# A change to a kernel

A Trainium2 kernel in Tile for eight cores. Each change is traced through the code before it is run; then its result is given, and at the end why.

## The reference

~~~python
import math
import jax, jax.numpy as jnp
from jax import lax
import numpy as np
D_MODEL = 1024
BATCH = 1
SEQ = 1024
DEPTH = 1
HEAD_DIM = 64
N_ATTN_HEADS = 8
ATTN_WIDTH = N_ATTN_HEADS * HEAD_DIM
LRU_WIDTH = D_MODEL - ATTN_WIDTH
N_LRU_BLOCKS = 8
LRU_BLOCK = LRU_WIDTH // N_LRU_BLOCKS
MIX_WIDTH = ATTN_WIDTH + LRU_WIDTH
IN_WIDTH = 3 * ATTN_WIDTH + 2 * LRU_WIDTH
CONV_WIDTH = 4
LRU_C = 8.0
D_FF = 4 * D_MODEL
BLOCK_Q = 128
EPS = 1e-6
kernel_name = 'hymba_style_rglru_stickbreaking_block'
def rms_norm(x, g):
    xf = x.astype(jnp.float32)
    y = xf * lax.rsqrt(jnp.mean(xf * xf, axis=-1, keepdims=True) + EPS)
    return (y * g.astype(jnp.float32)).astype(x.dtype)
def causal_depthwise_conv(u, w, b):
    S = u.shape[1]
    up = jnp.pad(u, ((0, 0), (CONV_WIDTH - 1, 0), (0, 0)))
    out = b
    for k in range(CONV_WIDTH):
        out = out + up[:, k:k + S] * w[k]
    return out
def _linear_rec_combine(left, right):
    a1, b1 = left
    a2, b2 = right
    return a1 * a2, a2 * b1 + b2
def rg_lru(u, w_rg, b_rg, w_ig, b_ig, lam):
    B, S, _ = u.shape
    ub = u.reshape(B, S, N_LRU_BLOCKS, LRU_BLOCK)
    r = jax.nn.sigmoid(jnp.einsum('bsnc,ncd->bsnd', ub, w_rg) + b_rg.reshape(N_LRU_BLOCKS, LRU_BLOCK))
    i = jax.nn.sigmoid(jnp.einsum('bsnc,ncd->bsnd', ub, w_ig) + b_ig.reshape(N_LRU_BLOCKS, LRU_BLOCK))
    r = r.reshape(B, S, LRU_WIDTH).astype(jnp.float32)
    i = i.reshape(B, S, LRU_WIDTH).astype(jnp.float32)
    log_a = -LRU_C * r * jax.nn.softplus(-lam.astype(jnp.float32))
    a = jnp.exp(log_a)
    mult = jnp.sqrt(-jnp.expm1(2.0 * log_a))
    bterm = mult * (i * u.astype(jnp.float32))
    _, h = lax.associative_scan(_linear_rec_combine, (a, bterm), axis=1)
    return h.astype(u.dtype)
def stick_breaking_attention(q, k, v):
    S = q.shape[1]
    scale = 1.0 / math.sqrt(HEAD_DIM)
    qf = q.astype(jnp.float32)
    kf = k.astype(jnp.float32)
    vf = v.astype(jnp.float32)
    outs = []
    for blk in range(S // BLOCK_Q):
        q0 = blk * BLOCK_Q
        end = q0 + BLOCK_Q
        z = jnp.einsum('bqhd,bkhd->bhqk', qf[:, q0:end], kf[:, :end]) * scale
        qpos = q0 + jnp.arange(BLOCK_Q)[:, None]
        kpos = jnp.arange(end)[None, :]
        mask = kpos < qpos
        log_one_minus = jnp.where(mask, jax.nn.log_sigmoid(-z), 0.0)
        suffix = lax.cumsum(log_one_minus, axis=3, reverse=True) - log_one_minus
        log_w = jax.nn.log_sigmoid(z) + suffix
        w = jnp.where(mask, jnp.exp(log_w), 0.0)
        outs.append(jnp.einsum('bhqk,bkhd->bqhd', w, vf[:, :end]))
    return jnp.concatenate(outs, axis=1).astype(v.dtype)
def hybrid_mixer(h, w_in, conv_w, conv_b, w_rg, b_rg, w_ig, b_ig, lam, q_norm_g, k_norm_g, w_out):
    B, S, _ = h.shape
    proj = h @ w_in
    q, k, v, xl, gl = jnp.split(proj, [ATTN_WIDTH, 2 * ATTN_WIDTH, 3 * ATTN_WIDTH, 3 * ATTN_WIDTH + LRU_WIDTH], axis=-1)
    q = rms_norm(q.reshape(B, S, N_ATTN_HEADS, HEAD_DIM), q_norm_g)
    k = rms_norm(k.reshape(B, S, N_ATTN_HEADS, HEAD_DIM), k_norm_g)
    v = v.reshape(B, S, N_ATTN_HEADS, HEAD_DIM)
    attn = stick_breaking_attention(q, k, v).reshape(B, S, ATTN_WIDTH)
    xl = causal_depthwise_conv(xl, conv_w, conv_b)
    lru = rg_lru(xl, w_rg, b_rg, w_ig, b_ig, lam) * jax.nn.gelu(gl)
    return jnp.concatenate([attn, lru], axis=-1) @ w_out
def sq_relu_mlp(h, w_up, w_down):
    return jnp.square(jax.nn.relu(h @ w_up)) @ w_down
def setup_float32(seed: int = 0) -> dict:
    key = jax.random.key(0)
    ks = jax.random.split(key, 17)
    f32 = jnp.float32
    nrm = lambda kk, shape, s: jax.random.normal(kk, shape, f32) * s
    a0 = jax.random.uniform(ks[10], (DEPTH, LRU_WIDTH), f32, minval=0.9, maxval=0.999)
    return {
        'x': jax.random.normal(ks[0], (BATCH, SEQ, D_MODEL), f32),
        'norm1_g': 1.0 + nrm(ks[1], (DEPTH, D_MODEL), 0.02),
        'w_in': nrm(ks[2], (DEPTH, D_MODEL, IN_WIDTH), D_MODEL ** -0.5),
        'conv_w': nrm(ks[3], (DEPTH, CONV_WIDTH, LRU_WIDTH), CONV_WIDTH ** -0.5),
        'conv_b': nrm(ks[4], (DEPTH, LRU_WIDTH), 0.01),
        'w_rg': nrm(ks[5], (DEPTH, N_LRU_BLOCKS, LRU_BLOCK, LRU_BLOCK), LRU_BLOCK ** -0.5),
        'b_rg': nrm(ks[6], (DEPTH, LRU_WIDTH), 0.01),
        'w_ig': nrm(ks[7], (DEPTH, N_LRU_BLOCKS, LRU_BLOCK, LRU_BLOCK), LRU_BLOCK ** -0.5),
        'b_ig': nrm(ks[8], (DEPTH, LRU_WIDTH), 0.01),
        'lru_lambda': jnp.log(a0) - jnp.log1p(-a0),
        'q_norm_g': 1.0 + nrm(ks[11], (DEPTH, HEAD_DIM), 0.02),
        'k_norm_g': 1.0 + nrm(ks[12], (DEPTH, HEAD_DIM), 0.02),
        'w_out': nrm(ks[13], (DEPTH, MIX_WIDTH, D_MODEL), MIX_WIDTH ** -0.5),
        'norm2_g': 1.0 + nrm(ks[14], (DEPTH, D_MODEL), 0.02),
        'w_up': nrm(ks[15], (DEPTH, D_MODEL, D_FF), D_MODEL ** -0.5),
        'w_down': nrm(ks[16], (DEPTH, D_FF, D_MODEL), D_FF ** -0.5),
    }
def reference_float32(x, norm1_g, w_in, conv_w, conv_b, w_rg, b_rg, w_ig, b_ig, lru_lambda, q_norm_g, k_norm_g, w_out, norm2_g, w_up, w_down):
    for l in range(DEPTH):
        h = rms_norm(x, norm1_g[l])
        x = x + hybrid_mixer(h, w_in[l], conv_w[l], conv_b[l], w_rg[l], b_rg[l], w_ig[l], b_ig[l],
                             lru_lambda[l], q_norm_g[l], k_norm_g[l], w_out[l])
        h = rms_norm(x, norm2_g[l])
        x = x + sq_relu_mlp(h, w_up[l], w_down[l])
    return x
_drawn_inputs = setup_float32
def setup_float32(seed=0):
    import zlib
    import numpy as np
    out = dict(_drawn_inputs(seed))
    spreads = {}
    factors = {'norm1_g': 4.154,
     'conv_b': 5.414,
     'b_rg': 33.672,
     'b_ig': 31.594,
     'q_norm_g': 8.0,
     'k_norm_g': 8.0,
     'norm2_g': 9.248}
    for name, (base, spread) in spreads.items():
        noise = np.random.default_rng([zlib.crc32(name.encode()), seed]).standard_normal(out[name].shape)
        drawn = base * np.exp(spread * noise) if base else spread * noise
        out[name] = __import__('jax').numpy.asarray(drawn.astype(out[name].dtype))
    for name, factor in factors.items():
        out[name] = (out[name] * factor).astype(out[name].dtype)
    return out
def setup_inputs():
    return {k: jnp.asarray(v).astype(jnp.bfloat16) for k, v in setup_float32(0).items()}
def reference(**inputs):
    out = reference_float32(**{k: v.astype(jnp.float32) for k, v in inputs.items()})
    return jax.tree.map(lambda v: v.astype(jnp.bfloat16), out)
~~~

## The kernel

This version passes the check below.

~~~python
from contextlib import ExitStack
import concourse.bass as bass
import concourse.tile as tile
from concourse import replica_groups as rg
from concourse import mybir
F32 = mybir.dt.float32
BF16 = mybir.dt.bfloat16
ALU = mybir.AluOpType
ACT = mybir.ActivationFunctionType
AX = mybir.AxisListType
_N_CORES = 8
EPS = 1e-6
ALL = ("core_a", "core_b", "hbm")
def input_shard_spec():
    return {
        "conv_w": (None, None, ALL),
        "conv_b": (None, ALL),
        "b_rg": (None, ALL),
        "b_ig": (None, ALL),
        "lru_lambda": (None, ALL),
        "w_rg": (None, ALL, None, None),
        "w_ig": (None, ALL, None, None),
        "w_out": (None, None, "hbm"),
        "w_up": (None, None, "hbm"),
        "w_down": (None, "hbm", None),
    }
def rev(ap):
    a = [list(d) for d in ap.ap]
    step, num = a[-1]
    a[-1] = [-step, num]
    return bass.AP(tensor=ap.tensor, offset=ap.offset + step * (num - 1), ap=a)
def kernel(tc, ins, outs):
    nc = tc.nc
    out = outs[0][0]
    x = ins["x"][0]
    w_in = ins["w_in"][0]
    w_out = ins["w_out"][0]
    w_up = ins["w_up"][0]
    w_down = ins["w_down"][0]
    V, S, G, T, Y = nc.vector, nc.scalar, nc.gpsimd, nc.tensor, nc.sync
    with ExitStack() as es:
        cst = es.enter_context(tc.sbuf_pool(name="cst", bufs=1))
        l1 = es.enter_context(tc.sbuf_pool(name="l1", bufs=1))
        wk = es.enter_context(tc.sbuf_pool(name="wk", bufs=2))
        sm = es.enter_context(tc.sbuf_pool(name="sm", bufs=2))
        ps = es.enter_context(tc.psum_pool(name="ps", bufs=2))
        pid_y = Y.partition_id()
        es.enter_context(tc.manual_schedule())
        S.preload_act_table_set("sigmoid_and_others")
        hT = [[cst.tile([128, 8, 64, 4], BF16, name=f"hT{c}{b}") for b in range(2)] for c in range(2)]
        mixr = [cst.tile([128, 8, 128], BF16, name=f"mixr{c}") for c in range(2)]
        wz = l1.tile([128, 512], BF16, tag="fin", name="wz")
        V.memset(wz[:], 0.0)
        ident = cst.tile([128, 128], BF16, name="ident")
        mask = cst.tile([128, 128], BF16, name="mask")
        G.memset(ident[:], 1.0)
        G.memset(mask[:], 0.0)
        G.affine_select(out=ident[:], in_=ident[:], pattern=[[-1, 128]], compare_op=ALU.is_equal, fill=0.0, base=0, channel_multiplier=1)
        G.affine_select(out=mask[:], in_=mask[:], pattern=[[-1, 128]], compare_op=ALU.is_gt, fill=-1e30, base=0, channel_multiplier=1)
        mhalf = cst.tile([128, 4], F32, name="mhalf")
        V.memset(mhalf[:], -0.5)
        Ib = []
        for b in range(2):
            t = cst.tile([128, 1025], F32, name=f"I{b}")
            V.memset(t[:, 1024:1025], 1.0)
            Ib.append(t)
        X = [cst.tile([128, 259], BF16, name=f"X{c}") for c in range(2)]
        V.memset(X[0][64:128, 0:3], 0.0)
        wrg = cst.tile([128, 128], BF16, name="wrg")
        wig = cst.tile([128, 128], BF16, name="wig")
        V.memset(wrg[:], 0.0)
        V.memset(wig[:], 0.0)
        xown = l1.tile([128, 1024], BF16, tag="x2b", name="xown")
        for c in range(2):
            Y.dma_start(out=xown[c * 64:(c + 1) * 64, :], in_=x[bass.ds(pid_y * 64 + c * 512, 64), :])
        prow1 = cst.tile([8, 128], BF16, name="prow1")
        Y.dma_start(out=prow1[:], in_=ins["norm1_g"][0].rearrange("(r c) -> r c", c=128))
        win = cst.tile([128, 8, 5, 64], BF16, name="win")
        w_in_v = w_in.rearrange("(k p) c -> p k c", p=128)
        for j in (3, 4, 0, 1, 2):
            Y.dma_start(out=win[:, :, j, :], in_=w_in_v[:, :, bass.ds(pid_y * 64 + j * 512, 64)])
        def dup(ap):
            r = ap.shape[0]
            return ap.unsqueeze(1).to_broadcast([r, 2, 64])
        prow = cst.tile([18, 128], BF16, name="prow")
        def prd(a, b):
            return prow[a:b, :].rearrange("r (h c) -> r h c", h=2)
        for r, nm in ((12, "conv_b"), (13, "b_rg"), (14, "b_ig"), (15, "lru_lambda"), (16, "q_norm_g"), (17, "k_norm_g")):
            G.dma_start(out=prd(r, r + 1), in_=dup(ins[nm][:, :]))
        Y.dma_start(out=prd(8, 12), in_=dup(ins["conv_w"][0]))
        own = (pid_y % 2) * 512
        half = [own, 512 - own]
        for e in range(2):
            Y.dma_start(out=prow[4 * e:4 * e + 4, :], in_=ins["norm2_g"][0, bass.ds(half[e], 512)].rearrange("(r c) -> r c", c=128))
        for t, nm in ((wrg, "w_rg"), (wig, "w_ig")):
            for h in range(2):
                Y.dma_start(out=t[h * 64:(h + 1) * 64, h * 64:(h + 1) * 64], in_=ins[nm][0, 0])
        res = [[t[:].rearrange("p r t k -> p r (t k)") for t in hc] for hc in hT]
        x2s = [[cst.tile([128, 256], BF16, name=f"x2s{c}{q}") for q in range(2)] for c in range(2)]
        dns = [cst.tile([128, 512], BF16, name=f"dns{c}") for c in range(2)]
        shared = [t[:] for t in hT[0] + hT[1] + mixr + x2s[0] + x2s[1] + dns]
        cc = es.enter_context(tc.collective(replica_groups=[list(range(8))], shared_outs=shared, sems=16))
        sems = list(cc.sems)
        def warm(n, nm, tag="z"):
            t = ps.tile([128, 512], F32, tag=tag, name=nm)
            for _ in range(n):
                T.matmul(t[:], lhsT=wz[:, 0:128], rhs=wz[:], start=True, stop=True)
        warm(8, "warm0")
        ss = cst.tile([128, 4], F32, name="ss")
        jk = [sm.tile([128, 512], BF16, tag="sq", name=f"jk{b}") for b in range(2)]
        S.activation(jk[0][:], xown[:, 0:512], ACT.Square, accum_out=ss[:, 0:1])
        V.scalar_tensor_tensor(out=jk[1][:], in0=xown[:, 512:1024], scalar=1.0, in1=xown[:, 512:1024], op0=ALU.mult, op1=ALU.mult, accum_out=ss[:, 1:2])
        V.tensor_tensor(out=ss[:, 2:3], in0=ss[:, 0:1], in1=ss[:, 1:2], op=ALU.add)
        V.tensor_scalar(out=ss[:, 2:3], in0=ss[:, 2:3], scalar1=1.0 / 1024, scalar2=EPS, op0=ALU.mult, op1=ALU.add)
        G.tensor_tensor(out=ss[:, 3:4], in0=ss[:, 2:3], in1=mhalf[:, 0:1], op=ALU.pow)
        dg = cst.tile([128, 128], BF16, name="dg")
        V.tensor_scalar(out=dg[:], in0=ident[:], scalar1=ss[:, 3:4], scalar2=None, op0=ALU.mult)
        hown = l1.tile([128, 2, 2, 64, 4], BF16, tag="h2", name="hown")
        hps = [ps.tile([128, 4, 2, 64], F32, tag="mm", bufs=3, name=f"hps{b}") for b in range(2)]
        for k in range(8):
            T.matmul(hps[k // 4][:, k % 4].rearrange("p c t -> p (c t)"), lhsT=xown[:, k * 128:(k + 1) * 128], rhs=dg[:], start=True, stop=True)
        pp1_ps = ps.tile([128, 8], BF16, tag="ms", bufs=1, name="pp1_ps")
        T.transpose(pp1_ps[:], prow1[:], ident[0:8, 0:8])
        warm(4, "warm1")
        pp_ps = ps.tile([128, 18], BF16, tag="ms", bufs=1, name="pp_ps")
        T.transpose(pp_ps[:], prow[:], ident[0:18, 0:18])
        warm(4, "warm2")
        for c in range(2):
            for b in range(2):
                if c == 0:
                    V.tensor_copy(out=hown[:, c, b, :, 0:2], in_=hps[b][:, 0:2, c, :].rearrange("p k t -> p t k"))
                    S.copy(hown[:, c, b, :, 2:4], hps[b][:, 2:4, c, :].rearrange("p k t -> p t k"))
                elif b == 0:
                    V.tensor_copy(out=hown[:, c, b], in_=hps[b][:, :, c, :].rearrange("p k t -> p t k"))
                else:
                    S.copy(hown[:, c, b], hps[b][:, :, c, :].rearrange("p k t -> p t k"))
                inc = cc.remote_dma_broadcast_einops(hT[c][b][:].rearrange("p r t k -> p r (t k)"), hown[:, c, b].rearrange("p t k -> p (t k)"), remote_sem=sems[[0, 12, 1, 13][2 * c + b]], repeat="R p f -> S p R f")
                cc.wait_inc(sems[[0, 12, 1, 13][2 * c + b]], inc, acquire=[hT[c][b][:]])
        scr2 = cst.tile([128, 4], F32, name="scr2")
        scr3 = cst.tile([1, 4], BF16, name="scr3")
        scr = cst.tile([1, 8], BF16, name="scr")
        xo = [cst.tile([128, 512], BF16, name=f"xo{c}") for c in range(2)]
        wo = cst.tile([128, 8, 512], BF16, name="wo")
        wu = cst.tile([128, 8, 2048], BF16, name="wu")
        wd = cst.tile([128, 16, 1024], BF16, name="wd")
        def load_wu(n, *es):
            for e in es or range(2):
                Y.dma_start(out=wu[:, 4 * e:4 * e + 4, n * 512:(n + 1) * 512], in_=w_up[bass.ds(half[e], 512), n * 512:(n + 1) * 512].rearrange("(k p) f -> p k f", p=128))
        def load_wd(e, q):
            Y.dma_start(out=wd[:, 8 * q:8 * q + 8, e * 512:(e + 1) * 512], in_=w_down[q * 1024:(q + 1) * 1024, bass.ds(half[e], 512)].rearrange("(m p) d -> p m d", p=128))
        def late_weights():
            Y.dma_start(out=scr2[64:65, 0:1], in_=carry[64:65, 1:2])
            load_wu(2, 1)
        def last_weights():
            Y.dma_start(out=scr3[:], in_=live["h2", 0][0:1, 0, 0:4])
            load_wu(3)
            for e in (1, 0):
                for q in range(2):
                    load_wd(e, q)
        pp1 = cst.tile([128, 8], F32, name="pp1")
        V.tensor_copy(out=pp1[:], in_=pp1_ps[:])
        for k in range(8):
            V.tensor_scalar(out=win[:, k], in0=win[:, k], scalar1=pp1[:, k:k + 1], scalar2=None, op0=ALU.mult)
        pp = cst.tile([128, 18], F32, name="pp")
        V.tensor_copy(out=pp[:], in_=pp_ps[:])
        gqk = cst.tile([128, 1], F32, name="gqk")
        bh = cst.tile([128, 2], F32, name="bh")
        dcv = cst.tile([128, 4, 128], BF16, name="dcv")
        sp2 = cst.tile([128, 1], F32, name="sp2")
        def params():
            V.tensor_tensor(out=gqk[:], in0=pp[:, 16:17], in1=pp[:, 17:18], op=ALU.mult)
            V.tensor_scalar(out=bh[:], in0=pp[:, 13:15], scalar1=0.5, scalar2=None, op0=ALU.mult)
            for k in range(4):
                V.tensor_scalar(out=dcv[:, k, :], in0=ident[:], scalar1=pp[:, 8 + k:9 + k], scalar2=None, op0=ALU.mult)
            S.activation(sp2[:], pp[:, 15:16], ACT.Softplus, scale=-1.0)
            S.preload_act_table_set("sigmoid_and_others")
            V.tensor_scalar(out=sp2[:], in0=sp2[:], scalar1=2.0, scalar2=None, op0=ALU.mult)
        vt = cst.tile([128, 8, 64], BF16, name="vt")
        qT = cst.tile([64, 1024], BF16, name="qT")
        kT = cst.tile([64, 1024], BF16, name="kT")
        mix = [cst.tile([128, 4, 2, 128], BF16, name=f"mix{c}") for c in range(2)]
        gls = [cst.tile([128, 256], BF16, name=f"gl{c}") for c in range(2)]
        carry = cst.tile([128, 4], F32, name="carry")
        live = {}
        def xg_mm(c, k0=0, k1=8):
            if k0 == 0:
                live["xg", c] = ps.tile([128, 512], F32, tag="mm", bufs=3, name=f"xg{c}")
            xg = live["xg", c]
            for k in range(k0, k1):
                T.matmul(xg[:], lhsT=win[:, k, 3:5, :].rearrange("p j c -> p (j c)"), rhs=hT[c][k // 4][:].rearrange("p r t k -> p (r t) k")[:, :, k % 4], start=(k == 0), stop=(k == 7))
        def xg_ev(c):
            Xc, xg = X[c], live["xg", c]
            if c == 1:
                S.copy(Xc[0:64, 0:259], xg[0:64, 253:512])
            else:
                V.tensor_copy(out=Xc[0:64, 0:259], in_=xg[0:64, 253:512])
                V.tensor_copy(out=X[1][64:128, 0:3], in_=xg[0:64, 509:512])
        def xg_ev2(c):
            S.copy(X[c][64:128, 3:259], live["xg", c][0:64, 0:256])
        def gl_ev(c):
            xg = live["xg", c]
            S.copy(gls[c][0:64, :], xg[64:128, 256:512])
            S.copy(gls[c][64:128, :], xg[64:128, 0:256])
        def qkv_mm(c, h, *tiles):
            i = 4 * c + 2 * h
            if ("pj", c, h) not in live:
                live["pj", c, h] = ps.tile([128, 2, 256], F32, tag="mm", bufs=3, name=f"pj{i}")
            pj = live["pj", c, h]
            for a in tiles or range(2):
                for k in range(8):
                    T.matmul(pj[:, a, 0:192], lhsT=hT[c][k // 4][:].rearrange("p r t k -> p (r t) k")[:, 128 * (2 * h + a):128 * (2 * h + a + 1), k % 4], rhs=win[:, k, 0:3, :].rearrange("p j c -> p (j c)"), start=(k == 0), stop=(k == 7))
        def qkv_sq(c, h):
            i = 4 * c + 2 * h
            pj = live["pj", c, h]
            sq = sm.tile([128, 2, 128], F32, tag="sq", name=f"sq{i}")
            S.activation(sq[:], pj[:, :, 0:128], ACT.Square)
            live["sq", c, h] = sq
        def qkv_v(c, h):
            i = 4 * c + 2 * h
            S.copy(vt[:, i:i + 2, :], live["pj", c, h][:, :, 128:192])
        def qkv_st(c, h):
            i = 4 * c + 2 * h
            st = sm.tile([128, 2, 4], F32, tag="st", name=f"st{i}")
            V.tensor_reduce(out=st[:, 0, :], in_=live["sq", c, h][:].rearrange("p a (j b) -> p (a j) b", j=2), axis=AX.X, op=ALU.add)
            V.tensor_scalar(out=st[:, 0, :], in0=st[:, 0, :], scalar1=64.0 * EPS, scalar2=None, op0=ALU.add)
            live["st", c, h] = st
        def qkv_pow(c, h):
            st = live["st", c, h]
            G.tensor_tensor(out=st[:, 1, :], in0=st[:, 0, :], in1=mhalf[:], op=ALU.pow)
        def qk_n(c, h):
            i = 4 * c + 2 * h
            pj, st = live["pj", c, h], live["st", c, h]
            qk = sm.tile([128, 2, 2, 64], BF16, tag="qk", name=f"qk{i}")
            V.tensor_tensor(out=qk[:], in0=pj[:, :, 0:128].rearrange("p a (j b) -> p a j b", j=2), in1=st[:, 1, :].rearrange("p (a j) -> p a j", a=2).unsqueeze(3).to_broadcast([128, 2, 2, 64]), op=ALU.mult)
            live["qk", c, h] = qk
        def qk_t(c, h):
            i = 4 * c + 2 * h
            qk = live["qk", c, h]
            qkT = ps.tile([128, 2, 128], BF16, tag="ms", bufs=1, name=f"qkT{i}")
            live["qkT", c, h] = qkT
            for a in range(2):
                T.transpose(qkT[:, a, :], qk[:, a].rearrange("p j b -> p (j b)"), ident[:])
            V.tensor_scalar(out=qT[:, i * 128:(i + 2) * 128], in0=qkT[0:64].rearrange("p a t -> p (a t)"), scalar1=gqk[0:64, :], scalar2=None, op0=ALU.mult)
        def k_ev(c, h):
            i = 4 * c + 2 * h
            qkT = live["qkT", c, h]
            S.copy(kT[:, i * 128:(i + 2) * 128], qkT[64:128].rearrange("p a t -> p (a t)"))
        def Z(i):
            n = (i + 1) * 128
            s = wk.tile([128, 1024], F32, tag="s", name=f"s{i}")
            for k0 in range(0, n, 512):
                m = min(512, n - k0)
                z = ps.tile([128, 512], F32, tag="z", name=f"z{i}_{k0}")
                last = k0 + m == n
                T.matmul(z[:, 0:m], lhsT=qT[:, i * 128:(i + 1) * 128], rhs=kT[:, k0:k0 + m], start=True, stop=not last)
                if last:
                    T.matmul(z[:, m - 128:m], lhsT=ident[:], rhs=mask[:], start=False, stop=True)
                live["z", i, k0] = z
            live["s", i] = s
        def SG(i):
            n = (i + 1) * 128
            for k0 in range(0, n, 512):
                m = min(512, n - k0)
                S.activation(live["s", i][:, k0:k0 + m], live["z", i, k0][:, 0:m], ACT.Sigmoid, scale=-8.0)
        def SC(i, eng=G):
            SCN(i)
            SUB(i, eng)
        def SCN(i):
            n = (i + 1) * 128
            o = 1024 - n
            I = Ib[i % 2]
            sr = rev(live["s", i][:, 0:n])
            V.tensor_tensor_scan(out=rev(I[:, o:1024]), data0=sr, data1=sr, initial=1.0, op0=ALU.mult, op1=ALU.min)
        def SUB(i, eng=G):
            n = (i + 1) * 128
            o = 1024 - n
            I = Ib[i % 2]
            w = wk.tile([128, 1024], BF16, tag="w", name=f"w{i}")
            eng.tensor_tensor(out=w[:, 0:n], in0=I[:, o + 1:1025], in1=I[:, o:1024], op=ALU.subtract)
            live["w", i] = w
        def W(i):
            w = live["w", i]
            tp = ps.tile([128, 8, 128], BF16, tag="tp", name=f"wtp{i}")
            for k in range(i + 1):
                T.transpose(tp[:, k, :], w[:, k * 128:(k + 1) * 128], ident[:])
            live["wtp", i] = tp
        def WE(i, eng=None):
            tp = live["wtp", i]
            wT = wk.tile([128, 8, 128], BF16, tag="wT", name=f"wT{i}")
            if eng is V:
                V.tensor_copy(out=wT[:, 0:i + 1], in_=tp[:, 0:i + 1])
            else:
                S.copy(wT[:, 0:i + 1], tp[:, 0:i + 1])
            live["wT", i] = wT
        def PV(i):
            wT, j = live["wT", i], i % 2
            if j == 0:
                live["po", i // 2] = ps.tile([64, 2, 128], F32, tag="ms", bufs=1, name=f"po{i}")
            po = live["po", i // 2]
            for k in range(i + 1):
                T.matmul(po[:, j, :], lhsT=vt[:, k, :], rhs=wT[:, k, :], start=(k == 0), stop=(k == i))
        def MX(g):
            S.copy(mix[g // 2][0:64, 2 * (g % 2):2 * (g % 2) + 2, :, :], live["po", g][:].unsqueeze(2).to_broadcast([64, 2, 2, 128]))
        def lt(nm, c, dt=F32):
            t = l1.tile([128, 256], dt, tag=nm, name=f"{nm}{c}")
            live[nm, c] = t
            return t
        def lru_u(c):
            gl, Xc = gls[c][:], X[c]
            u_ps = ps.tile([128, 256], F32, tag="z", name=f"u_ps{c}")
            for k in range(4):
                T.matmul(u_ps[:], lhsT=dcv[:, k, :], rhs=Xc[:, k:k + 256], start=(k == 0), stop=(k == 3))
            u = lt("u", c, BF16)
            S.activation(u[:], u_ps[:], ACT.Identity, bias=pp[:, 12:13])
        def lru_g2(c):
            gl = gls[c][:]
            g2 = lt("g2", c)
            S.activation(g2[:], gl, ACT.Square, scale=0.044715 ** 0.5)
        def lru_g2v(c):
            gl, g2 = gls[c][:], live["g2", c]
            V.scalar_tensor_tensor(out=g2[:], in0=g2[:], scalar=1.0, in1=gl, op0=ALU.add, op1=ALU.mult)
        def lru_g(c):
            u = live["u", c]
            ri = ps.tile([128, 2, 256], F32, tag="z", name=f"ri{c}")
            T.matmul(ri[:, 0, :], lhsT=wrg[:], rhs=u[:], start=True, stop=True)
            T.matmul(ri[:, 1, :], lhsT=wig[:], rhs=u[:], start=True, stop=True)
            live["ri", c] = ri
        def lru_r(c):
            ri = live["ri", c]
            S.activation(lt("tr", c)[:], ri[:, 0, :], ACT.Tanh, bias=bh[:, 0:1], scale=0.5)
            S.activation(lt("ti", c)[:], ri[:, 1, :], ACT.Tanh, bias=bh[:, 1:2], scale=0.5)
        def lru_t(c):
            S.activation(lt("th", c)[:], live["tr", c][:], ACT.Tanh, bias=sp2[:], scale=sp2[:])
        def lru_tg(c):
            tg = lt("tg", c)
            S.activation(tg[:], live["g2", c][:], ACT.Tanh, scale=(2.0 / 3.141592653589793) ** 0.5)
        def lru_v(c):
            b, u = lt("b", c), live["u", c]
            if c == 0:
                G.tensor_tensor(out=b[:], in0=live["ti", c][:], in1=u[:], op=ALU.mult)
                G.tensor_tensor(out=b[:], in0=b[:], in1=u[:], op=ALU.add)
            else:
                V.scalar_tensor_tensor(out=b[:], in0=live["ti", c][:], scalar=1.0, in1=u[:], op0=ALU.add, op1=ALU.mult)
        def lru_d(c):
            d, r = lt("d", c), lt("rc", c)
            V.tensor_scalar(out=d[:], in0=live["th", c][:], scalar1=1.0, scalar2=None, op0=ALU.add)
            V.reciprocal(out=r[:], in_=d[:])
        def lru_br(c):
            b = live["b", c]
            G.tensor_tensor(out=b[:], in0=b[:], in1=live["rc", c][:], op=ALU.mult)
        def lru_a(c):
            G.tensor_scalar(out=lt("a", c)[:], in0=live["rc", c][:], scalar1=2.0, scalar2=-1.0, op0=ALU.mult, op1=ALU.add)
        def lru_vg(c):
            tg = live["tg", c]
            V.scalar_tensor_tensor(out=tg[:], in0=tg[:], scalar=1.0, in1=gls[c][:], op0=ALU.add, op1=ALU.mult)
        def lru_e(c):
            S.preload_act_table_set("sqrt_and_others")
            S.activation(lt("sqt", c)[:], live["th", c][:], ACT.Sqrt)
        def tanh_set():
            S.preload_act_table_set("sigmoid_and_others")
        def lru_h(c):
            a, b, sq, tg = live["a", c], live["b", c], live["sqt", c], live["tg", c]
            V.scalar_tensor_tensor(out=b[:], in0=b[:], scalar=0.5, in1=sq[:], op0=ALU.mult, op1=ALU.mult)
            h = lt("h", c)
            init = 0.0 if c == 0 else carry[64:128, 1:2]
            V.tensor_tensor_scan(out=h[64:128, :], data0=a[64:128, :], data1=b[64:128, :], initial=init, op0=ALU.mult, op1=ALU.add)
            V.tensor_copy(out=carry[0:64, 0:1], in_=h[64:128, 255:256])
            for q in range(2):
                sl = slice(64 * (1 - q), 64 * (1 - q) + 64)
                if q == 1:
                    V.tensor_tensor_scan(out=h[sl, :], data0=a[sl, :], data1=b[sl, :], initial=carry[0:64, 0:1], op0=ALU.mult, op1=ALU.add)
                    if c == 0:
                        V.tensor_copy(out=carry[64:128, 1:2], in_=h[0:64, 255:256])
                for e in range(2):
                    (G if q == 0 else V).tensor_tensor(out=mix[c][64:128, 2 * q:2 * q + 2, e, :], in0=h[sl, :].rearrange("p (a b) -> p a b", a=2), in1=tg[sl, :].rearrange("p (a b) -> p a b", a=2), op=ALU.mult)
        def send(peer, sem, dst, src, acquire):
            for arm in tc.SwitchCoreId(engines=(mybir.EngineType.Pool,), n=128):
                r = arm.logical % 8
                phys = [rg.logical_to_physical_core_id(arm.logical - r + q) for q in range(8)]
                mask = lambda q: rg.get_dma_mask_from_physical(phys[q], phys[peer(q)])
                pa = rg.PhysicalAddress.from_phys(phys[peer(r)])
                cc.remote_dma(dst(r), src, remote_sem=sem, pid=pa.pnc, routing_id=pa.rid, dma_engine_mask=mask(r))
                n = sum(bin(mask(q)).count("1") for q in range(8) if peer(q) == r)
                if n:
                    cc.wait_inc(sem, n, acquire=[acquire])
        def sibling(r):
            return r ^ 1
        def a2a(c):
            inc = cc.remote_dma_broadcast_einops(mixr[c][:], mix[c][:].rearrange("p a b t -> p (a b t)"), remote_sem=sems[2 + c], rearrange="R p (S t) -> S p R t")
            cc.wait_inc(sems[2 + c], inc, acquire=[mixr[c][:]])
        def y_mm(c, q):
            y = live["y", c, q] = ps.tile([128, 256], F32, tag="mm", bufs=3, name=f"y{c}{q}")
            cols = slice(256 * q, 256 * q + 256)
            if c == 0:
                T.matmul(y[:], lhsT=ident[:], rhs=xo[c][:, cols], start=True, stop=False)
            for k in range(8):
                T.matmul(y[:], lhsT=mixr[c][:, k, :], rhs=wo[:, k, cols], start=(c == 1 and k == 0), stop=(k == 7))
            if q == 0:
                live["x2", c] = wk.tile([128, 512], F32, tag="x2", name=f"x2{c}")
                live["x2b", c] = l1.tile([128, 512], BF16, tag="x2b", name=f"x2b{c}")
                live["h2", c] = l1.tile([128, 8, 128], BF16, tag="h2", name=f"h2{c}")
                live["s2", c] = sm.tile([128, 4], F32, tag="s2", name=f"s2{c}")
        def y_out(c, q, dst):
            cols = slice(256 * q, 256 * q + 256)
            if c == 0:
                S.copy(dst[:, cols], live["y", c, q][:])
            else:
                V.tensor_tensor(out=dst[:, cols], in0=live["y", c, q][:], in1=xo[c][:, cols], op=ALU.add)
        def y_b(c, q):
            y_out(c, q, live["x2b", c])
        def y_send(c, q):
            send(sibling, sems[4 + c + 10 * q], lambda r: x2s[c][q][:], live["x2b", c][:, 256 * q:256 * q + 256], x2s[c][q][:])
        def y_x(c):
            for q in range(2):
                y_out(c, q, live["x2", c])
        def y_sq(c):
            jk = sm.tile([128, 512], BF16, tag="sq", name=f"jk{c}")
            s2 = live["s2", c]
            S.activation(jk[:], live["x2", c][:], ACT.Square, accum_out=s2[:, 0:1])
            for q in range(2):
                S.activation(jk[:, 0:256], x2s[c][q][:], ACT.Square, accum_out=s2[:, 1 + q:2 + q])
        def y_t(c, e, q=0):
            if e:
                tp = live["htp", c, e, q] = ps.tile([128, 2, 128], BF16, tag="tp", name=f"htp{c}{e}{q}")
                for k in range(2):
                    T.transpose(tp[:, k, :], x2s[c][q][:, k * 128:(k + 1) * 128], ident[:])
            else:
                tp = live["htp", c, e, q] = ps.tile([128, 4, 128], BF16, tag="tp", name=f"htp{c}{e}")
                for k in range(4):
                    T.transpose(tp[:, k, :], live["x2b", c][:, k * 128:(k + 1) * 128], ident[:])
        def y_h(c, e, q=0):
            k0, n = 4 * e + 2 * q, 4 - 2 * e
            V.tensor_tensor(out=live["h2", c][:, k0:k0 + n, :], in0=live["htp", c, e, q][:], in1=pp[:, k0:k0 + n].unsqueeze(2).to_broadcast([128, n, 128]), op=ALU.mult)
        def up_mm(c, n, *es):
            h2 = live["h2", c]
            if ("actT", c) not in live:
                live["actT", c] = l1.tile([128, 16, 128], BF16, tag="actT", name=f"actT{c}")
            if ("up", c, n) not in live:
                live["up", c, n] = ps.tile([128, 4, 128], F32, tag="mm", bufs=3, name=f"up{c}{n}")
            up = live["up", c, n]
            for e, j in {(): [(None, j) for j in range(4)], (0,): [(0, 0)], (1,): [(1, 0), (None, 1), (None, 2), (None, 3)], (2,): [(1, 0), (None, 1)], (3,): [(None, 2), (None, 3)]}[es]:
                m = 4 * n + j
                for k in range(8) if e is None else range(4 * e, 4 * e + 4):
                    T.matmul(up[:, j, :], lhsT=wu[:, k, m * 128:(m + 1) * 128], rhs=h2[:, k, :], start=(k == 0), stop=(k == 7))
        def up_ev(c, n):
            ru = wk.tile([128, 4, 128], BF16, tag="ru", name=f"ru{c}{n}")
            S.activation(ru[:], live["up", c, n][:], ACT.Relu)
            live["ru", c, n] = ru
        def up_a(c, n):
            ru = live["ru", c, n]
            V.tensor_tensor(out=live["actT", c][:, 4 * n:4 * n + 4, :], in0=ru[:], in1=ru[:], op=ALU.mult)
        def r2_v(c):
            s2 = live["s2", c]
            r2 = sm.tile([128, 2], F32, tag="r2", name=f"r2{c}")
            V.tensor_reduce(out=r2[:, 0:1], in_=s2[:, 0:3], axis=AX.X, op=ALU.add)
            V.tensor_scalar(out=r2[:, 0:1], in0=r2[:, 0:1], scalar1=1.0 / 1024, scalar2=EPS, op0=ALU.mult, op1=ALU.add)
            V.reciprocal(out=r2[:, 1:2], in_=r2[:, 0:1])
            live["r2", c] = r2
        def dn_mm(c, e, c0=0, c1=512, m0=0, m1=16):
            if (c, e, c0) not in live:
                live[c, e, c0] = ps.tile([128, c1 - c0], F32, tag="mm", bufs=3, name=f"dn{c}{e}{c0}")
            for m in range(m0, m1):
                T.matmul(live[c, e, c0][:], lhsT=live["actT", c][:, m, :], rhs=wd[:, m, e * 512 + c0:e * 512 + c1], start=(m == 0), stop=(m == 15))
        def dn_sib(c):
            po = wk.tile([128, 512], BF16, tag="po", name=f"po{c}")
            V.tensor_scalar(out=po[:], in0=live[c, 1, 0][:], scalar1=live["r2", c][:, 1:2], scalar2=None, op0=ALU.mult)
            live["po_s", c] = po
        def dn_sib_send(c):
            send(sibling, sems[6 + c], lambda r: dns[c][:], live["po_s", c][:], dns[c][:])
        def dn_pre(c):
            x2 = live["x2", c]
            V.tensor_tensor(out=x2[:], in0=x2[:], in1=dns[c][:], op=ALU.add)
        def dn_own(c, c0=0, c1=512):
            fo = wk.tile([128, c1 - c0], BF16, tag="fo", name=f"fo{c}{c0}")
            V.scalar_tensor_tensor(out=fo[:], in0=live[c, 0, c0][:], scalar=live["r2", c][:, 1:2], in1=live["x2", c][:, c0:c1], op0=ALU.mult, op1=ALU.add)
            if c1 - c0 == 512:
                for b in range(2):
                    send(lambda r: 0, sems[8 + b], lambda r: res[c][b][:, r], fo[:, 256 * b:256 * b + 256], res[c][b])
            else:
                b, o = c0 // 256, c0 % 256
                part = res[c][b][:, :, o:o + c1 - c0]
                send(lambda r: 0, sems[4 if o else 10 + b], lambda r: part[:, r], fo[:], part)
        def store(c, c0, c1):
            b, o = c0 // 256, c0 % 256
            part = res[c][b][:, :, o:o + c1 - c0].rearrange("p (a b) f -> p a b f", b=2)
            for q in range(2):
                (S if q else Y).dma_start(out=out[c * 512:(c + 1) * 512, q * 512 + c0:q * 512 + c1].rearrange("(a p) f -> p a f", p=128), in_=part[:, :, q])
        xg_mm(0)
        qkv_mm(0, 0)
        params()
        xg_ev(0)
        Y.dma_start(out=scr[0:1, 0:1], in_=X[0][0:1, 8:9])
        for c in range(2):
            Y.dma_start(out=xo[c][:], in_=x[bass.ds((pid_y // 2) * 128 + c * 512, 128), bass.ds(own, 512)])
        for h in range(2):
            Y.dma_start(out=wo[h * 64:(h + 1) * 64], in_=w_out[h * 512:(h + 1) * 512, :].rearrange("(k p) d -> p k d", p=64))
        for n in range(2):
            load_wu(n)
        load_wu(2, 0)
        xg_ev2(0)
        gl_ev(0)
        qkv_mm(0, 1)
        qkv_sq(0, 0)
        qkv_st(0, 0)
        qkv_pow(0, 0)
        qkv_v(0, 0)
        lru_g2(0)
        lru_g2v(0)
        qkv_sq(0, 1)
        lru_u(0)
        lru_tg(0)
        qkv_st(0, 1)
        qk_n(0, 0)
        qkv_pow(0, 1)
        lru_vg(0)
        xg_mm(1, 0, 2)
        lru_g(0)
        qk_t(0, 0)
        lru_r(0)
        k_ev(0, 0)
        lru_v(0)
        lru_t(0)
        xg_mm(1, 2, 4)
        qk_n(0, 1)
        Z(0)
        qk_t(0, 1)
        Z(1)
        SG(0)
        k_ev(0, 1)
        SG(1)
        SC(0)
        lru_d(0)
        lru_br(0)
        SC(1)
        lru_a(0)
        xg_mm(1, 4, 6)
        Z(2)
        Z(3)
        SG(2)
        SG(3)
        lru_e(0)
        xg_mm(1, 6, 8)
        qkv_v(0, 1)
        SC(2)
        W(0)
        W(1)
        WE(0, V)
        WE(1, V)
        qkv_mm(1, 0)
        SCN(3)
        SUB(3, V)
        W(2)
        PV(0)
        PV(1)
        WE(2)
        W(3)
        xg_ev(1)
        xg_ev2(1)
        WE(3)
        MX(0)
        lru_h(0)
        qkv_mm(1, 1, 0)
        PV(2)
        PV(3)
        MX(1)
        a2a(0)
        lru_u(1)
        qkv_mm(1, 1, 1)
        late_weights()
        qkv_sq(1, 0)
        gl_ev(1)
        qkv_st(1, 0)
        qkv_pow(1, 0)
        lru_g(1)
        qkv_sq(1, 1)
        qkv_v(1, 0)
        qkv_v(1, 1)
        qkv_st(1, 1)
        qkv_pow(1, 1)
        warm(2, "warm3", "tp")
        qk_n(1, 0)
        qk_n(1, 1)
        y_mm(0, 0)
        y_b(0, 0)
        y_send(0, 0)
        y_mm(0, 1)
        y_b(0, 1)
        y_send(0, 1)
        tanh_set()
        qk_t(1, 0)
        k_ev(1, 0)
        y_t(0, 0)
        y_h(0, 0)
        last_weights()
        lru_r(1)
        y_x(0)
        qk_t(1, 1)
        k_ev(1, 1)
        Z(4)
        SG(4)
        up_mm(0, 0, 0)
        up_mm(0, 1, 0)
        warm(2, "warm4", "tp")
        y_t(0, 1, 0)
        y_h(0, 1, 0)
        y_t(0, 1, 1)
        y_h(0, 1, 1)
        SC(4)
        up_mm(0, 0, 2)
        Z(5)
        SG(5)
        up_mm(0, 0, 3)
        up_mm(0, 1, 1)
        lru_t(1)
        lru_g2(1)
        SC(5)
        up_ev(0, 0)
        y_sq(0)
        Z(6)
        SG(6)
        W(4)
        WE(4, V)
        lru_g2v(1)
        lru_tg(1)
        r2_v(0)
        up_a(0, 0)
        lru_v(1)
        lru_d(1)
        lru_br(1)
        lru_a(1)
        up_mm(0, 2)
        up_ev(0, 1)
        SC(6)
        Z(7)
        SG(7)
        up_a(0, 1)
        W(5)
        WE(5, V)
        PV(4)
        up_ev(0, 2)
        lru_e(1)
        up_mm(0, 3)
        SC(7)
        W(6)
        WE(6, V)
        PV(5)
        MX(2)
        up_a(0, 2)
        lru_vg(1)
        dn_mm(0, 1, m1=8)
        up_ev(0, 3)
        up_a(0, 3)
        W(7)
        WE(7)
        PV(6)
        lru_h(1)
        dn_mm(0, 1, m0=8, m1=12)
        PV(7)
        MX(3)
        a2a(1)
        dn_mm(0, 1, m0=12)
        dn_sib(0)
        dn_mm(0, 0, m1=3)
        y_mm(1, 0)
        y_b(1, 0)
        y_send(1, 0)
        y_mm(1, 1)
        y_b(1, 1)
        y_send(1, 1)
        dn_sib_send(0)
        y_x(1)
        dn_mm(0, 0, m0=3, m1=8)
        y_t(1, 0)
        y_h(1, 0)
        dn_pre(0)
        dn_mm(0, 0, m0=8)
        y_t(1, 1, 0)
        y_h(1, 1, 0)
        y_t(1, 1, 1)
        y_h(1, 1, 1)
        dn_own(0)
        up_mm(1, 0, 0)
        up_mm(1, 1, 0)
        up_mm(1, 0, 1)
        up_ev(1, 0)
        up_a(1, 0)
        y_sq(1)
        store(0, 0, 256)
        store(0, 256, 512)
        up_mm(1, 1, 1)
        up_ev(1, 1)
        up_a(1, 1)
        r2_v(1)
        up_mm(1, 2)
        up_ev(1, 2)
        up_a(1, 2)
        up_mm(1, 3)
        up_ev(1, 3)
        up_a(1, 3)
        dn_mm(1, 1)
        dn_sib(1)
        dn_sib_send(1)
        dn_mm(1, 0, 0, 256)
        dn_mm(1, 0, 256, 512)
        dn_pre(1)
        dn_own(1, 0, 256)
        dn_own(1, 256, 512)
        store(1, 0, 256)
        store(1, 256, 512)
~~~

## The check

Each version is built for the chip and then run in the instruction-level simulator with its race detector on. The run must end, and the outputs must be finite and agree with the reference within bounds. A version can fail by a data race, a semaphore race, a deadlock, NaN or inf, wrong values, a read of memory that it has not written, or a refusal by the build. The simulator fills memory that was never written with NaN and refuses most reads of bytes that still belong to an earlier tile. Tile gives a tile its slot at its first write; tiles of one tag take their slots in the order in which the code first writes them, while other ready work may be reordered; a deadlock over slots is found when the kernel is built.

## Change 1, to the kernel above

~~~diff
--- before.py
+++ after.py
@@ -57,6 +57,8 @@
         G.memset(mask[:], 0.0)
         G.affine_select(out=ident[:], in_=ident[:], pattern=[[-1, 128]], compare_op=ALU.is_equal, fill=0.0, base=0, channel_multiplier=1)
         G.affine_select(out=mask[:], in_=mask[:], pattern=[[-1, 128]], compare_op=ALU.is_gt, fill=-1e30, base=0, channel_multiplier=1)
+        lnb = cst.tile([128, 1], F32, name="lnb")
+        V.memset(lnb[:], 1e-18)
         mhalf = cst.tile([128, 4], F32, name="mhalf")
         V.memset(mhalf[:], -0.5)
         Ib = []
@@ -167,6 +169,7 @@
         bh = cst.tile([128, 2], F32, name="bh")
         dcv = cst.tile([128, 4, 128], BF16, name="dcv")
         sp2 = cst.tile([128, 1], F32, name="sp2")
+        nsp4 = cst.tile([128, 1], F32, name="nsp4")
         def params():
             V.tensor_tensor(out=gqk[:], in0=pp[:, 16:17], in1=pp[:, 17:18], op=ALU.mult)
             V.tensor_scalar(out=bh[:], in0=pp[:, 13:15], scalar1=0.5, scalar2=None, op0=ALU.mult)
@@ -175,6 +178,7 @@
             S.activation(sp2[:], pp[:, 15:16], ACT.Softplus, scale=-1.0)
             S.preload_act_table_set("sigmoid_and_others")
             V.tensor_scalar(out=sp2[:], in0=sp2[:], scalar1=2.0, scalar2=None, op0=ALU.mult)
+            V.tensor_scalar(out=nsp4[:], in0=sp2[:], scalar1=-2.0, scalar2=None, op0=ALU.mult)
         vt = cst.tile([128, 8, 64], BF16, name="vt")
         qT = cst.tile([64, 1024], BF16, name="qT")
         kT = cst.tile([64, 1024], BF16, name="kT")
@@ -341,26 +345,23 @@
                 G.tensor_tensor(out=b[:], in0=b[:], in1=u[:], op=ALU.add)
             else:
                 V.scalar_tensor_tensor(out=b[:], in0=live["ti", c][:], scalar=1.0, in1=u[:], op0=ALU.add, op1=ALU.mult)
-        def lru_d(c):
-            d, r = lt("d", c), lt("rc", c)
-            V.tensor_scalar(out=d[:], in0=live["th", c][:], scalar1=1.0, scalar2=None, op0=ALU.add)
-            V.reciprocal(out=r[:], in_=d[:])
-        def lru_br(c):
+        def lru_ab(c):
             b = live["b", c]
-            G.tensor_tensor(out=b[:], in0=b[:], in1=live["rc", c][:], op=ALU.mult)
-        def lru_a(c):
-            G.tensor_scalar(out=lt("a", c)[:], in0=live["rc", c][:], scalar1=2.0, scalar2=-1.0, op0=ALU.mult, op1=ALU.add)
+            V.scalar_tensor_tensor(out=b[:], in0=live["a", c][:], scalar=1.0, in1=b[:], op0=ALU.add, op1=ALU.mult)
         def lru_vg(c):
             tg = live["tg", c]
             V.scalar_tensor_tensor(out=tg[:], in0=tg[:], scalar=1.0, in1=gls[c][:], op0=ALU.add, op1=ALU.mult)
         def lru_e(c):
-            S.preload_act_table_set("sqrt_and_others")
-            S.activation(lt("sqt", c)[:], live["th", c][:], ACT.Sqrt)
+            l1t = lt("l1t", c)
+            S.preload_act_table_set("natural_log_exp_and_others")
+            S.activation(l1t[:], live["th", c][:], ACT.Ln, bias=lnb[:])
+            S.activation(lt("a", c)[:], live["tr", c][:], ACT.Exp, scale=nsp4[:], bias=nsp4[:])
+            S.activation(lt("sqt", c)[:], l1t[:], ACT.Exp, scale=0.5)
         def tanh_set():
             S.preload_act_table_set("sigmoid_and_others")
         def lru_h(c):
             a, b, sq, tg = live["a", c], live["b", c], live["sqt", c], live["tg", c]
-            V.scalar_tensor_tensor(out=b[:], in0=b[:], scalar=0.5, in1=sq[:], op0=ALU.mult, op1=ALU.mult)
+            V.scalar_tensor_tensor(out=b[:], in0=b[:], scalar=0.25, in1=sq[:], op0=ALU.mult, op1=ALU.mult)
             h = lt("h", c)
             init = 0.0 if c == 0 else carry[64:128, 1:2]
             V.tensor_tensor_scan(out=h[64:128, :], data0=a[64:128, :], data1=b[64:128, :], initial=init, op0=ALU.mult, op1=ALU.add)
@@ -529,10 +530,7 @@
         k_ev(0, 1)
         SG(1)
         SC(0)
-        lru_d(0)
-        lru_br(0)
         SC(1)
-        lru_a(0)
         xg_mm(1, 4, 6)
         Z(2)
         Z(3)
@@ -549,6 +547,7 @@
         qkv_mm(1, 0)
         SCN(3)
         SUB(3, V)
+        lru_ab(0)
         W(2)
         PV(0)
         PV(1)
@@ -558,6 +557,8 @@
         xg_ev2(1)
         WE(3)
         MX(0)
+        qkv_sq(1, 0)
+        gl_ev(1)
         lru_h(0)
         qkv_mm(1, 1, 0)
         PV(2)
@@ -567,14 +568,13 @@
         lru_u(1)
         qkv_mm(1, 1, 1)
         late_weights()
-        qkv_sq(1, 0)
-        gl_ev(1)
         qkv_st(1, 0)
         qkv_pow(1, 0)
         lru_g(1)
         qkv_sq(1, 1)
         qkv_v(1, 0)
         qkv_v(1, 1)
+        tanh_set()
         qkv_st(1, 1)
         qkv_pow(1, 1)
         warm(2, "warm3", "tp")
@@ -586,10 +586,10 @@
         y_mm(0, 1)
         y_b(0, 1)
         y_send(0, 1)
-        tanh_set()
         qk_t(1, 0)
         k_ev(1, 0)
         y_t(0, 0)
+        warm(1, "warm5", "tp")
         y_h(0, 0)
         last_weights()
         lru_r(1)
@@ -600,7 +600,7 @@
         SG(4)
         up_mm(0, 0, 0)
         up_mm(0, 1, 0)
-        warm(2, "warm4", "tp")
+        warm(3, "warm4", "tp")
         y_t(0, 1, 0)
         y_h(0, 1, 0)
         y_t(0, 1, 1)
@@ -625,9 +625,6 @@
         r2_v(0)
         up_a(0, 0)
         lru_v(1)
-        lru_d(1)
-        lru_br(1)
-        lru_a(1)
         up_mm(0, 2)
         up_ev(0, 1)
         SC(6)
@@ -647,6 +644,7 @@
         MX(2)
         up_a(0, 2)
         lru_vg(1)
+        lru_ab(1)
         dn_mm(0, 1, m1=8)
         up_ev(0, 3)
         up_a(0, 3)
~~~

### Trace

1. The diff, hunk by hunk.
- `lnb` [128,1] F32 in `cst`, filled by `V.memset(lnb[:], 1e-18)`.
- `nsp4` [128,1] F32 in `cst`, written on V in `params()` as `sp2 * -2.0`.
- `lru_d`, `lru_br`, `lru_a` vanish with tags `d` and `rc`. `lru_ab` is new on V. `lru_e` now writes `l1t`, `a` and `sqt` on S. `lru_h` uses 0.25.
- Calls of the three removed functions go for c=0. `lru_ab(0)` enters after `SUB(3, V)`.
- `qkv_sq(1, 0)` and `gl_ev(1)` move ahead of `lru_h(0)`. `tanh_set()` moves up to just after `qkv_v(1, 1)`.
- `warm(1, "warm5", "tp")` enters between `y_t(0, 0)` and `y_h(0, 0)`. `warm4` has 3 matmuls.
- Calls of the removed functions go for c=1. `lru_ab(1)` enters after `lru_vg(1)`.

2. Is the new algebra equal to the old? Let s = softplus(-lambda), so `sp2` = 2s after doubling. `tr` = tanh(half of the gate), so r = (1+tr)/2 and log_a = -4s(1+tr).
`th` = tanh(sp2*tr + sp2) = tanh(2s(1+tr)) = tanh(-log_a/2).
Old: rc = 1/(1+th), a = 2*rc - 1 = (1-th)/(1+th), which is exp(log_a).
New: `nsp4` = -4s and `ACT.Exp, scale=nsp4[:], bias=nsp4[:]` on `tr` gives exp(-4s*tr - 4s) = exp(log_a). They are equal.

3. Does the factor on b survive? Since a + 1 = 2*rc, `lru_ab` multiplies b by 2*rc where `lru_br` multiplied by rc. `lru_h` halves its scalar from 0.5 to 0.25. The products 0.5*rc and 0.25*2*rc are the same. `sqt` = exp(0.5*ln(th + 1e-18)) stands for sqrt(th). Had the scalar stayed at 0.5, the recurrence would be doubled; it did not.

4. Can Ln or Exp produce a non-finite value? ACTIVATE computes func(scale*in + bias) per the Trainium skill's "ScalarE: Activation LUTs". `th` comes from tanh of sp2*(1+tr), and tr is at least -1, so th is not negative. At th = 0 the Ln argument is 1e-18, ln is about -41.4, and exp(-20.7) is about 1e-9. With a0 in 0.9 to 0.999, s lies roughly in 0.001 to 0.105, so th is usually from 1e-4 to a few tenths. The exponent of `a` is at most 0 and at least about -0.85, so `a` lies in (0.4, 1]. Nothing overflows.

5. Who writes `lnb` and `nsp4` before their reads? `lnb` is filled near the start on V over all 128 rows; the first read is `lru_e(0)`. `nsp4` is written in `params()` right after the doubling of `sp2` on the same engine, with Tile making the semaphore. `params()` is called before every `lru_*`. Both are [128,1] F32 in SBUF, the form that `sp2` and `pp[:, 12:13]` already take.

6. Are `a`, `b`, `tr` and `th` live where read? For c=0, S runs `lru_r(0)` (tr), `lru_t(0)` (th), then SG(0..3), then `lru_e(0)`, so `tr` and `th` exist. `lru_v(0)` wrote b on G earlier. `lru_ab(0)` on V reads `a` and `b`, and `lru_h(0)` follows it on V. For c=1, `lru_r(1)`, `lru_t(1)`, `lru_v(1)`, `lru_e(1)`, `lru_vg(1)`, `lru_ab(1)`, `lru_h(1)` come in that order. `live["a", c]` is set in `lru_e` before `lru_ab` looks it up, so no Python key is missing.

7. Do the bufs=1 tags of `l1` deadlock? `tr` gains a last reader: the Exp in `lru_e(0)`. The next writer is `lru_r(1)`, later on the same engine. `a` (c=1) is first written in `lru_e(1)` and needs `lru_h(0)`'s scans on V, long past. `l1t` is both written and read on S. Tags `d` and `rc` disappear and `l1t` appears, so SBUF shrinks by about 1 KiB per partition, less the two small columns.

8. Does V block on S in a circle at `lru_ab(0)`? V before it: `SC(2)`, `WE(0, V)`, `WE(1, V)`, `SCN(3)`, `SUB(3, V)`. It waits for S's `lru_e(0)`. S's earlier work ends with SG(2) and SG(3), which need s slots freed by SCN(0) and SCN(1), both earlier on V, and z tiles from T. T's Z(2) and Z(3) need `qT` and `kT`, written earlier. Nothing on S before `lru_e(0)` depends on a V instruction after `lru_ab(0)`. At `lru_ab(1)`, S needs `up_ev(0, 2)`, fed by `up_mm(0, 2)`, whose `h2` was written far earlier on V. No cycle.

9. The moved evacuations: `qkv_sq(1, 0)` reads pj(1,0), filled by `qkv_mm(1, 0)` before `SCN(3)`. Its `sq` slot (bufs=2) is that of sq(0,0), read by `qkv_st(0, 0)`. `gl_ev(1)` reads xg(1), finished by `xg_mm(1, 6, 8)`, and writes `gls[1]`, which no c=0 function reads. mm rotation: xg0, pj00, pj01, xg1, pj10, pj11, y00; y00 needs xg1 freed, and an earlier `gl_ev(1)` only frees it sooner. S does not wait on `lru_h(0)` for either.

10. Are the activation tables right at each call? After `lru_e(0)` and before the moved `tanh_set()`, S runs copies, `lru_u(1)`'s Identity and Square. Copy is filler in every set by the Trainium skill's ScalarE page, which also says the back end puts a load before any activation that needs one. The Tanh of `lru_r(1)`, Sigmoid of SG(4..7), `lru_t(1)` and `lru_tg(1)` all come after `tanh_set()` and before `lru_e(1)`. After `lru_e(1)` only Relu, Square and copies follow. The set `natural_log_exp_and_others` is listed with both exp and ln.

11. Does `warm5` upset tag `tp` (bufs=2)? Order: warm3 A, htp00 B, warm5 A, then warm4, htp010, htp011, wtp4. warm5 needs warm3 finished, T only. warm4 needs one of the two slots free; T's `up_mm(0, 0, 0)` ahead of it already needs the `h2` of `y_h(0, 0)` on V. Of T's work, V before `y_h(0, 0)` waits only for what was issued earlier. Nothing reads warm5 or warm4, and T has by then waited for `y_h(0, 0)`, so htp010 finds a slot. wtp4 needs `y_h(0, 1, 0)`, earlier on V. Tile [128,512] F32 is one bank, with 3+2+2+1 = 8 banks unchanged. `wz` has tag `fin` alone and stays live.

12. Operand legality: `lru_ab` takes two F32 SBUF tensors, both from partition 0, and writes in place elementwise. No quadrant mismatch and no PSUM.

13. Weighing: no fault emerged. The riskiest new access is V reading `a` in `lru_ab(0)`, now produced on S; it is closed by `lru_e(0)` being issued before it and Tile's dependency on `live["a", c]`. The remaining doubt is how the table set is handled. The forecast is a pass.

Verdict before the run: it passes the check (chance of passing: 90 in 100).

### Result

The version passed the check.

## Why change 1 passed

A near version gave wrong values:

~~~text
AssertionError: relative error 2.705716e-01 > 2e-2
assert 0.27057164040637527 < 0.02
~~~

From that version to this one:

~~~diff
--- before.py
+++ after.py
@@ -362,5 +362,5 @@
         def lru_h(c):
             a, b, sq, tg = live["a", c], live["b", c], live["sqt", c], live["tg", c]
-            V.scalar_tensor_tensor(out=b[:], in0=b[:], scalar=0.5, in1=sq[:], op0=ALU.mult, op1=ALU.mult)
+            V.scalar_tensor_tensor(out=b[:], in0=b[:], scalar=0.25, in1=sq[:], op0=ALU.mult, op1=ALU.mult)
             h = lt("h", c)
             init = 0.0 if c == 0 else carry[64:128, 1:2]
@@ -558,4 +558,6 @@
         WE(3)
         MX(0)
+        qkv_sq(1, 0)
+        gl_ev(1)
         lru_h(0)
         qkv_mm(1, 1, 0)
@@ -567,6 +569,4 @@
         qkv_mm(1, 1, 1)
         late_weights()
-        qkv_sq(1, 0)
-        gl_ev(1)
         qkv_st(1, 0)
         qkv_pow(1, 0)
@@ -575,4 +575,5 @@
         qkv_v(1, 0)
         qkv_v(1, 1)
+        tanh_set()
         qkv_st(1, 1)
         qkv_pow(1, 1)
@@ -586,8 +587,8 @@
         y_b(0, 1)
         y_send(0, 1)
-        tanh_set()
         qk_t(1, 0)
         k_ev(1, 0)
         y_t(0, 0)
+        warm(1, "warm5", "tp")
         y_h(0, 0)
         last_weights()
@@ -600,5 +601,5 @@
         up_mm(0, 0, 0)
         up_mm(0, 1, 0)
-        warm(2, "warm4", "tp")
+        warm(3, "warm4", "tp")
         y_t(0, 1, 0)
         y_h(0, 1, 0)
~~~

The change rewrites how the recurrence input is formed, and the constant that closes the rewrite is the easiest part to lose. Before it, `lru_br` multiplied b by `rc` = 1/(1+th), and `lru_h` applied 0.5, the half that GELU needs because `lru_vg` forms (1+tanh)·gl. Now `lru_ab` multiplies b by `a` + 1. Since a = 2·rc − 1, that factor is 2·rc, so b arrives twice as large. `scalar=0.25` in `lru_h` brings it back: 0.25·2·rc = 0.5·rc.

The near version kept `scalar=0.5`. The first hunk shows that line; the other hunks only move calls and a table preload, and add warm-up matmuls whose results nothing reads. Every b is then doubled, and with a zero initial state and a linear scan every h doubles too, as does the LRU half of each `mix` tile, partitions 64 to 127. Nothing is racing or non-finite, so the check reports only `relative error 2.705716e-01 > 2e-2`. The message names no line; that the scalar is the cause follows from the algebra in the code.

The decay itself is unaffected: `nsp4` is −4s, so Exp gives exp(−4s(1+tr)), the same value as (1−th)/(1+th). The bias `lnb` of 1e-18 keeps Ln finite at th = 0.

The trace in hindsight. The forecast was right. Step 3 decided it: 0.5·rc and 0.25·2·rc agree, and it predicted the doubling with which the near version's wrong values are consistent. 

Step 13 ranked V's read of `a` as the riskiest access, whereas the evidence from the near version concerns the scalar. Step 10 rested partly on the back end placing table loads: the ScalarE page names relu, copy, identity and abs as fillers, and does not list Square for the Ln and Exp set. The pass does not settle that doubt for the chip, which was not run.

To carry over. When a factor is replaced by an algebraically related one, here 1/(1+th) by a + 1 = 2/(1+th), carry the constant through to the last multiply and confirm that its scalar changed to match.
